# A change to a kernel

A Trainium2 kernel in raw Bass. Each change is traced through the code before it is run; then its result is given, and at the end why.

## The inputs

From the reference program:

~~~python
D_MODEL = 1024
BATCH = 1
SEQ = 256
DEPTH = 1
N_MEM = 256
SSD_EXPAND = 2
D_INNER = SSD_EXPAND * D_MODEL
SSD_HEAD_DIM = 64
SSD_HEADS = D_INNER // SSD_HEAD_DIM
SSD_GROUPS = 4
SSD_STATE = 128
CONV_WIDTH = 4
SSD_CHUNK = 128
XBC_DIM = D_INNER + 2 * SSD_GROUPS * SSD_STATE
MLA_HEADS = 16
QK_NOPE_DIM = 64
QK_ROPE_DIM = 32
QK_HEAD_DIM = QK_NOPE_DIM + QK_ROPE_DIM
V_HEAD_DIM = 64
Q_LORA_RANK = 384
KV_LORA_RANK = 256
ROPE_THETA = 10000.0
Q_BLOCK = 128
XA_HEADS = 4
XA_HEAD_DIM = D_MODEL // XA_HEADS
N_EXPERT_GROUPS = 4
EXPERTS_PER_GROUP = 8
N_EXPERTS = N_EXPERT_GROUPS * EXPERTS_PER_GROUP
TOP_K = 2
D_EXPERT = 256
RMS_EPS = 1e-6
IN_SPLITS = (D_INNER, XBC_DIM, SSD_HEADS, Q_LORA_RANK, KV_LORA_RANK, QK_ROPE_DIM, D_MODEL, D_MODEL)
IN_PROJ_DIM = D_INNER + XBC_DIM + SSD_HEADS + Q_LORA_RANK + KV_LORA_RANK + QK_ROPE_DIM + 2 * D_MODEL
PLE_DIM = 256
MIX_WIDTH = D_MODEL
HG_WIDTH = D_MODEL // 2
HG_HEADS = 4
HG_DK = HG_WIDTH // HG_HEADS
HG_CHUNK = 64
def setup_inputs(seed=0):
    out = dict(first_inputs(seed))
    for name, value in second_inputs(seed + 1).items():
        if name != "x":
            out[name + "_2"] = value
    return out
def setup_inputs(seed=0):
    import zlib
    import numpy as np
    out = dict(_drawn_inputs(seed))
    spreads = {}
    factors = {'ssd_norm': 3.183,
     'q_a_norm': 8.0,
     'kv_a_norm': 4.364,
     'norm_xattn': 5.792,
     'norm_mem': 3.575,
     'b_router_group': 22.523,
     'b_router_expert': 25.839,
     'hg_out_norm_2': 2.814,
     'norm_moe': 6.75,
     'sb_out_norm_2': 2.807}
    for name, (base, spread) in spreads.items():
        noise = np.random.default_rng([zlib.crc32(name.encode()), seed]).standard_normal(out[name].shape)
        drawn = base * np.exp(spread * noise) if base else spread * noise
        out[name] = jnp.asarray(drawn.astype(out[name].dtype))
    for name, factor in factors.items():
        out[name] = (out[name] * factor).astype(out[name].dtype)
    return out
~~~

## The kernel

This version passes the check below. Parts that the changes do not touch are left out, as marked.

~~~python
import numpy as np
import concourse.bass as bass
from concourse import mybir
F32 = mybir.dt.float32
F32R = mybir.dt.float32r
I32 = mybir.dt.int32
U8 = mybir.dt.uint8
ALU = mybir.AluOpType
ACT = mybir.ActivationFunctionType
AX = mybir.AxisListType
KB = 1024
NEG = -1.0e30
EPS = 1e-6
NRAW = 4
NSPL = 3
PIECE = 2048
CAP = 64
def flat(x):
    if x is None:
        return []
    if isinstance(x, list):
        return [t for y in x for t in flat(y)]
    return [x]
class Prog:
    ENGINES = ("pe", "act", "dve", "pool", "sp")
    def __init__(self, part):
        self.part = part
        self.q = {e: [] for e in self.ENGINES}
        self.held = {e: [] for e in self.ENGINES}
        self.end = {}
        self.count = {}
        self.table = self.TABLES[ACT.Ln if part in ("start", "end") else ACT.Silu]
        self.tables = {0: self.table}
    TABLES = {ACT.Ln: "natural_log_exp_and_others", ACT.Exp: "natural_log_exp_and_others",
              ACT.Silu: "silu_and_others", ACT.Sigmoid: "sigmoid_and_others", ACT.Sin: "silu_and_others"}
    def put(self, e, fn, after, chain=True):
        waits = flat(after) + self.held[e]
        self.held[e] = []
        if chain and e in ("act", "dve", "pool") and e in self.end:
            waits.append((e, self.end[e], self.part))
        self.end[e] = len(self.q[e])
        self.q[e].append((fn, waits, None))
        return e, len(self.q[e]) - 1, self.part
    def dma(self, out, in_, sem, after=None, eng="sp"):
        waits = flat(after) + self.held[eng]
        self.held[eng] = []
        self.count[sem] = self.count.get(sem, 0) + 16
        self.q[eng].append((lambda e: e.dma_start(out, in_), waits, sem))
        return "dma", sem, self.count[sem]
    def last(self):
        return [(e, self.end[e], self.part) for e in ("pe", "act", "dve", "pool") if e in self.end]
    def barrier(self):
        for e in ("pe", "act", "dve", "pool"):
            self.held[e] += [t for t in self.last() if t[0] != e]
    def act(self, out, in_, func, after=None, chain=True, **kw):
        table = self.TABLES.get(func, self.table)
        if table != self.table:
            self.table = self.tables[len(self.q["act"])] = table
        return self.put("act", lambda e: e.activation(out, in_, func, **kw), after, chain)
    def tt(self, out, a, b, op, after=None, chain=True):
        return self.put("dve", lambda e: e.tensor_tensor(out, a, b, op), after, chain)
    def ts(self, out, a, s1, s2, op0, op1=None, after=None):
        if op1 is None:
            return self.put("dve", lambda e: e.tensor_scalar(out, a, s1, None, op0), after)
        return self.put("dve", lambda e: e.tensor_scalar(out, a, s1, s2, op0, op1), after)
    def stt(self, out, a, s, b, op0, op1, after=None):
        return self.put("dve", lambda e: e.scalar_tensor_tensor(out=out, in0=a, scalar=s, in1=b, op0=op0, op1=op1), after)
    def red(self, out, a, op, after=None):
        return self.put("dve", lambda e: e.tensor_reduce(out, a, AX.X, op), after)
    def copy(self, out, a, after=None):
        return self.put("dve", lambda e: e.tensor_copy(out, a), after)
    def mm(self, out, lhsT, rhs, start=True, stop=True, after=None, loose=False):
        return self.put("pe", lambda e: e.matmul(out, lhsT, rhs, start=start, stop=stop, skip_group_check=loose), after)
    def tr(self, out, in_, ident, after=None):
        return self.put("pe", lambda e: e.transpose(out, in_, ident), after)
    def emit(self, nc, sems):
        need = {e: set() for e in self.ENGINES}
        plans = {}
        for e in self.ENGINES:
# ... lines 80 to 99 left out
            plans[e] = plan
        for e, n, _ in self.last():
            need[e].add(n)
        value = {}
# ... lines 104 to 108 left out
        def run(e, eng):
            for i, (fn, todo, sem) in enumerate(plans[e]):
# ... lines 111 to 120 left out
                elif i in need[e]:
                    ins.then_inc(sems[e + self.part], 1)
            for key, n, _ in self.last():
                eng.wait_ge(sems[key + self.part], value[key][n])
        return run
class Weights:
    def __init__(self, P, raw, hi, lo, seq):
        self.P, self.raw, self.hi, self.lo, self.seq = P, raw, hi, lo, seq
        self.base, self.slots = 0, len(hi)
        self.rec = []
        self.nload = self.nsplit = self.i = 0
        self.limit = len(seq) if seq is not None else 0
        self.split_tok, self.load_tok, self.free_tok = {}, {}, {}
    def _load(self, j):
        views, n = self.seq[j][:2]
        s = j % NRAW
        tok = None
        for off, a, b, v in views:
            dst = self.raw[s][:, off:off + a * b].rearrange("p (a b) -> p a b", a=a) if len(views) == 1 else None
            if dst is None:
                tot = sum(x[2] for x in views)
                dst = self.raw[s][:, 0:a * tot].rearrange("p (a b) -> p a b", a=a)[:, :, off:off + b]
            tok = self.P.dma(dst, v, f"w{s}", after=self.split_tok.get(j - NRAW))
        self.load_tok[j] = tok
    def _split(self, j):
        n, maps = self.seq[j][1:]
        s, d = j % NRAW, (j - self.base) % self.slots
        raw, hi, lo = self.raw[s], self.hi[d], self.lo[d]
        for dst, src in maps or [(lambda x: x[:, 0:n], lambda x: x[:, 0:n])]:
            t = self.P.act(dst(hi), src(raw), ACT.Copy, after=[self.load_tok[j], self.free_tok.get(j - self.slots)], chain=False)
            self.split_tok[j] = self.P.tt(dst(lo), src(raw), dst(hi).bitcast(F32), ALU.subtract,
                                          after=[t, self.load_tok[j], self.free_tok.get(j - self.slots)], chain=False)
    def preload(self):
        while self.nload < NRAW:
            self._load(self.nload)
            self.nload += 1
    def ahead(self):
        while self.nsplit < self.limit and self.nsplit < self.i + self.slots and \
                (self.nsplit < self.slots or self.nsplit - self.slots in self.free_tok):
            while self.nload < len(self.seq) and self.nload <= self.nsplit:
                self._load(self.nload)
                self.nload += 1
            self._split(self.nsplit)
            self.nsplit += 1
        while self.nload < len(self.seq) and self.nload - NRAW < self.nsplit:
            self._load(self.nload)
            self.nload += 1
# ... lines 168 to 189 left out
    def free(self, i, tok):
        self.free_tok[i] = tok
    def state(self):
        return self.nload, self.nsplit, self.i, dict(self.load_tok)
    def enter(self, P, state, limit, hi, lo):
        self.P, self.limit = P, limit
        self.nload, self.nsplit, self.i, load = state
        self.hi, self.lo, self.base, self.slots = hi, lo, self.i, len(hi)
        self.load_tok = dict(load)
        self.split_tok = {j: None for j in range(self.nsplit)}
        self.free_tok = {j: None for j in range(self.i)}
class Banks:
    def __init__(self, P, banks):
        self.P, self.banks, self.i = P, banks, 0
        self.tok = [None] * len(banks)
    def get(self, among=None):
        among = among or range(len(self.banks))
        among = list(among)
        b = among[self.i % len(among)]
        self.i += 1
        t, self.tok[b] = self.tok[b], None
        return b, self.banks[b], t
    def free(self, b, tok):
        self.tok[b] = flat(tok)
NCONST = 8
def constants():
# ... lines 216 to 233 left out
    for i in range(7):
        L = 2 << i
        same = (p[:, None] // L) == (p[None, :] // L)
        masks[:, i, :] = same & ((p[:, None] % L) < L // 2) & ((p[None, :] % L) >= L // 2)
    reset = np.tile((np.arange(1024) % 64 != 0).astype(np.float32)[None, :], (128, 1))
    slots = np.concatenate([np.tile(np.arange(256, dtype=np.float32)[None, :], (128, 1)),
                            (128 * np.arange(16)[None, :] + p[:, None]).astype(np.float32)], axis=1)
    return {"c_slots": slots, "c_mat": cst, "c_masks": masks.reshape(128, 7 * 128), "c_reset": reset}
def program(nc, I, out, parts, mem, seq, bounds, taps=None):
    P = parts["start"]
    W = Weights(P, mem["raw"], mem["hi"][:NSPL], mem["lo"][:NSPL], seq)
    W.limit = bounds[0]
    B = Banks(P, mem["ps"])
    ends = []
    def enter(name, state, limit, count, more=0):
        nonlocal P
        P = parts[name]
        P.count = dict(count)
        W.enter(P, state, limit, mem["hi"][:NSPL + more], mem["lo"][:NSPL + more])
        B.P = P
        B.tok = [None] * len(B.banks)
        busy[0] = None
    def tap(name, ap, after):
        if taps is not None:
            t = P.dma(taps[name], ap, "taps", after=after)
            for e in ("pe", "act", "dve"):
                P.held[e].append(t)
    def kp(v, kt):
        return v.rearrange("(k p) n -> p k n", p=128)
# ... lines 263 to 270 left out
    R = mem["R"]
# ... lines 272 to 316 left out
    def split(h, l, src, after):
        t = P.act(h, src, ACT.Copy, after=after)
        return P.tt(l, src, h.bitcast(F32), ALU.subtract, after=[t] + flat(after))
    busy = [None]
    def norm_steps(res, src, nt, D, gain, dst, after, ng=1):
        n, half = ng * nt, nt // 2 if nt % 4 == 0 else 0
        t = P.act(T8[:, 0:n, :], src[:, 0:n, :], ACT.Square, after=[after, busy[0]])
        for k in range(n):
            t_hg = P.act(T8b[:, k, :], src[:, k, :], ACT.Copy, after=[t_vec], scale=gain[:, k:k + 1])
        v = T8[:, 0:n, :].rearrange("p (g k) n -> p g k n", g=ng)
        if half:
            t = P.tt(v[:, :, 0:half, :], v[:, :, 0:half, :], v[:, :, half:nt, :], ALU.add, after=[t])
        yield
        b, ps, tf = B.get()
        m = half or nt
        for k in range(m):
            tm = P.mm(ps[:, 0:256 * ng], ones[:, :], v[:, :, k, :], k == 0, k == m - 1, after=[t, tf, t_ones])
        r = mem["rs"][:, 0:256 * ng]
        t = P.act(r, ps[:, 0:256 * ng], ACT.Ln, after=[tm, t_eps, busy[0]], scale=1.0 / D, bias=epsc)
        B.free(b, t)
        t = P.act(r, r, ACT.Exp, scale=-0.5)
        yield
        cuts = list(range(0, n, nt)) if ng > 1 else [0, n // 2] if n % 4 == 0 else [0]
        for k0, k1 in zip(cuts, cuts[1:] + [n]):
            g = k0 // nt
            t2 = P.tt(dst[:, k0:k1, :], T8b[:, k0:k1, :], r[:, 256 * g:256 * g + 256].unsqueeze(1).broadcast_to([128, k1 - k0, 256]),
                      ALU.mult, after=[t, t_hg])
            res.append((k0, k1, t2))
        busy[0] = t2
    def norm(*args):
        res = []
        finish(norm_steps(res, *args))
        return res
    class Ready(list):
        pass
    def norm_split_steps(ready, src, nt, D, gain, h, l, after, ng=1):
        res = []
        yield from norm_steps(res, src, nt, D, gain, T8b, after, ng)
        for k0, k1, t in res:
            busy[0] = split(h[:, k0:k1, :], l[:, k0:k1, :], T8b[:, k0:k1, :], [t])
            ready += [busy[0]] * (k1 - k0)
    def norm_split(*args):
        ready = Ready()
        finish(norm_split_steps(ready, *args))
        return ready
    def triple(ps, h, l, xh, xl, kt, first, last, after, k0=0, loose=False, hl=None):
        tiles = next((x for x in after if isinstance(x, Ready) and len(x) == kt), None)
        after = [x for x in after if x is not tiles]
        for k in range(kt):
            st, sp = first and k == 0, last and k == kt - 1
            t = tiles[k] if tiles else None
            P.mm(ps, h(k), xh(k), st, False, after=[after, t], loose=loose)
            P.mm(ps, h(k), xl(k), False, False, loose=loose)
            t = P.mm(ps, l(k), xh(k), False, sp, loose=loose)
        return t
    side = []
    def advance():
        if side:
            try:
                next(side[0])
            except StopIteration:
                side.pop(0)
    def finish(gen=None):
        if gen is not None:
            for _ in gen:
                pass
        while gen is None and side:
            advance()
    def linear(w, c0, ncol, xh, xl, kt, ready, evac, k_cols=256):
        for c in range(c0, c0 + ncol, k_cols):
            h, l, tw, i = W.next([(0, kt, k_cols, kp(w, kt)[:, :, c:c + k_cols])])
            b, ps, tf = B.get()
            nt = k_cols // 128
            for j in range(nt):
                t = triple(ps[:, 256 * j:256 * j + 256], lambda k: h[:, k, 128 * j:128 * j + 128],
                           lambda k: l[:, k, 128 * j:128 * j + 128], lambda k: xh[:, k, :], lambda k: xl[:, k, :],
                           kt, True, True, [tw, tf, ready])
            W.free(i, t)
            B.free(b, evac((c - c0) // 128, nt, ps[:, 0:256 * nt].rearrange("p (t n) -> p t n", t=nt), t))
            advance()
    def linear_tok(w, c0, ncol, xh, xl, kt, ready, evac):
        for c in range(c0, c0 + ncol, 256):
            h, l, tw, i = W.next([(0, kt, 256, kp(w, kt)[:, :, c:c + 256])])
            b, ps, tf = B.get()
            for j in range(2):
                t = triple(ps[:, 256 * j:256 * j + 256], lambda k: xh[:, k, 128 * j:128 * j + 128],
                           lambda k: xl[:, k, 128 * j:128 * j + 128], lambda k: h[:, k, :], lambda k: l[:, k, :],
                           kt, True, True, [tw, tf, ready])
            W.free(i, t)
            B.free(b, evac(c - c0, ps[:, :].rearrange("p (t n) -> p t n", t=2), t))
            advance()
    def transposes(dst, srcs, after):
        toks = []
        for g in range(0, len(srcs), 4):
            b, ps, tf = B.get()
            n = min(4, len(srcs) - g)
            for j in range(n):
                t = P.tr(ps[:, 128 * j:128 * j + 128], srcs[g + j], ident, after=[after, tf, t_id])
            t = P.copy(dst(g, n), ps[:, 0:128 * n].rearrange("p (a n) -> p a n", a=n), after=[t])
            B.free(b, t)
            toks.append(t)
        return toks[-1]
# ... lines 419 to 441 left out
    dtT, acT = R("dtT", [128, 256], F32, 20 * KB), R("acT", [128, 256], F32, 21 * KB)
    dtk = R("dtk", [128, 2, 2, 32], F32, 22 * KB)
    qa, ckv, kpe = R("qa", [128, 3, 256], F32, 10 * KB), R("ckv", [128, 2, 256], F32, 13 * KB), R("kpe", [128, 256], F32, 15 * KB)
    P.barrier()
    rep4 = [(lambda x: x[:, 0:1024].rearrange("p (k c d) -> p k c d", k=8, c=4),
             lambda x: x[:, 0:256].rearrange("p (k d) -> p k d", k=8).unsqueeze(2).broadcast_to([128, 8, 4, 32]))]
    h, l, tw, i = W.next([(0, 8, 32, kp(w_in, 8)[:, :, 5120:5152])], rep4, 1024)
    b, ps, tf = B.get()
# ... lines 450 to 452 left out
    s1, s2, s3 = T8[:, 4, :], T8[:, 5, :], T8[:, 6, :]
    t = P.ts(s1, ps[:, 0:256], dtb, None, ALU.add, after=[t, t_c])
    B.free(b, t)
    t = P.act(s2, s1, ACT.Abs, after=[t])
    t = P.act(s2, s2, ACT.Exp, after=[t], scale=-1.0)
    t = P.act(s3, s2, ACT.Ln, scale=1.0, bias=1.0)
    t_dt = P.stt(dtT[:, :], s1, 0.0, s3, ALU.max, ALU.add, after=[t])
    t = P.act(small[:, 3:4], alog, ACT.Exp, after=[t_c])
    t = P.ts(s1, dtT[:, :], small[:, 3:4], -1.0, ALU.mult, ALU.mult, after=[t])
    for c in range(2):
        t_ac = P.put("dve", lambda e, c=c: e.tensor_tensor_scan(
            acT[:, 128 * c:128 * c + 128], ones[:, 0:128], s1[:, 128 * c:128 * c + 128], 0.0, ALU.mult, ALU.add), [t_ones])
    dest = [(qa, 0), (qa, 1), (qa, 2), (ckv, 0), (ckv, 1)]
    def ev_lora(f, n, ps, t, base):
        for j in range(n):
            d, k = dest[base + j]
            t = P.copy(d[:, k, :], ps[:, j, :], after=[t])
        return t
# ... lines 471 to 483 left out
    for j, src in enumerate((dtT, acT)):
        for c in range(2):
            n = 2 * j + c
            t = P.tr(ps[:, 128 * n:128 * n + 128], src[:, 128 * c:128 * c + 128], ident, after=[tf, t_dt, t_ac])
    t_dtk = P.copy(dtk[:, :, :, :], ps[:, :].rearrange("p (a c n) -> p a c n", a=2, c=2)[:, :, :, 0:32], after=[t])
    B.free(b, t_dtk)
    tap("dtT", dtT[:, :], t_dtk)
    tap("acT", acT[:, :], t_dtk)
    for j in range(2):
        t_dsk = P.copy(dsk[64 * j:64 * j + 64, :],
# ... lines 494 to 496 left out
    t = P.copy(tmp, posi[:, :], after=[t_c, t_u])
    t = P.ts(ang, tmp, invf, None, ALU.mult)
    TWO = 2.0 * np.pi
    C1 = 6.28125
# ... lines 501 to 503 left out
    MAGIC = 12582912.0
    for i, shift in ((0, np.pi / 2), (1, 0.0)):
        P.ts(nn, ang, 1.0 / TWO, shift / TWO, ALU.mult, ALU.add)
        P.ts(nn, nn, MAGIC, MAGIC, ALU.add, ALU.subtract)
        P.stt(tmp, nn, -C1, ang, ALU.mult, ALU.add)
        P.stt(tmp, nn, -C2, tmp, ALU.mult, ALU.add)
        P.stt(tmp, nn, -C3, tmp, ALU.mult, ALU.add)
        P.ts(tmp, tmp, float(np.float32(shift)), None, ALU.add)
        P.ts(tmp, tmp, float(np.float32(3.1415925)), float(np.float32(-3.1415925)), ALU.min, ALU.max)
        t = P.copy(cs[:, i, :], tmp)
    t_cs = P.act(cs[:, :, :], cs[:, :, :], ACT.Sin, after=[t])
    tap("cs", cs[:, :, :], t_cs)
    BT, CT = R("BT", [128, 4, 256], F32, 0), R("CT", [128, 4, 256], F32, 4 * KB)
    xs = R("xs", [128, 16, 256], F32, 24 * KB)
    xdt = R("xdt", [128, 2, 2048], F32, 40 * KB)
    Btok = R("Btok", [128, 4, 128], F32, 8 * KB)
    cw, cb = col["conv_w"], col["conv_b"]
# ... lines 521 to 523 left out
    def ev_conv(ch, n, ps, t, put):
        toks = []
        for j in range(n):
            c = ch + j
            s = slot[0] % 4
            slot[0] += 1
            a = acc[:, s, :]
            t1 = P.act(a, ps[:, j, :], ACT.Identity, after=[t, t_vec, acc_tok[s]],
                       scale=cw[:, 72 + c:73 + c], bias=cb[:, c:c + 1])
            for k in range(3):
                sh = 3 - k
                t1 = P.stt(a[:, sh:256], ps[:, j, 0:256 - sh], cw[:, 24 * k + c:24 * k + c + 1], a[:, sh:256],
                           ALU.mult, ALU.add, after=[t1])
            t2 = P.act(put(c), a, ACT.Silu, after=[t1])
            acc_tok[s] = t2
            toks.append(t1)
        last_silu[0] = t2
        return toks
    last_silu = [None]
    linear(w_in, 4096, 1024, xh, xl, 8, t_u,
           lambda f, n, ps, t: ev_conv(16 + f, n, ps, t, lambda c: BT[:, c - 16, :] if c < 20 else CT[:, c - 20, :]))
    t_bc = last_silu[0]
    linear(w_in, 2048, 2048, xh, xl, 8, t_u, lambda f, n, ps, t: ev_conv(f, n, ps, t, lambda c: xs[:, c, :]))
    t_xs = last_silu[0]
    tap("BT", BT[:, :, :], t_bc)
    tap("xs", xs[:, :, :], t_xs)
    b, ps, tf = B.get()
    for g in range(4):
        t = P.tr(ps[:, 128 * g:128 * g + 128], BT[:, g, 0:128], ident, after=[t_bc, tf])
    t_btok = P.copy(Btok[:, :, :], ps[:, :].rearrange("p (a n) -> p a n", a=4), after=[t])
    B.free(b, t_btok)
    for c in range(2):
        for g in range(4):
            b, ps, tf = B.get()
            for j in range(4):
                t = P.tr(ps[:, 128 * j:128 * j + 128], xs[:, 4 * g + j, 128 * c:128 * c + 128], ident, after=[t_xs, tf])
            t_xdt = P.tt(xdt[:, c, 512 * g:512 * g + 512].rearrange("p (h d) -> p h d", d=64),
                         ps[:, :].rearrange("p (h d) -> p h d", d=64),
                         dtk[:, 0, c, 8 * g:8 * g + 8].unsqueeze(2).broadcast_to([128, 8, 64]), ALU.mult, after=[t, t_dtk])
            B.free(b, t_xdt)
    acb = R("acb", [128, 8, 256], F32, 56 * KB)
    M = R("M", [128, 2, 8, 128], F32, 64 * KB)
    CE = R("CE", [128, 8, 128], F32, 72 * KB)
    xw = R("xw", [128, 512], F32, 16 * KB)
    S0 = R("S0", [128, 512], F32, 18 * KB)
    dte = R("dte", [128, 8], F32, 23 * KB)
    CB = R("CB", [128, 2, 128], F32, 20 * KB)
    below = R("below", [128, 128], F32, 23 * KB + 512)
    P.ts(below[:, :], n_sl, 0.0, None, ALU.is_equal, after=[t_c])
    def ssd_steps():
        t_y = t_pe = None
        for g in range(4):
            for q in range(4):
                b, ps, tf = B.get()
                for j in range(2):
                    hd = 8 * g + 2 * q + j
                    t = P.mm(ps[:, 256 * j:256 * j + 256], ident[0:32, hd:hd + 1].broadcast_to([32, 128]), acT[0:32, :],
                             after=[t_ac, tf])
                t_acb = P.act(acb[:, 2 * q:2 * q + 2, :], ps[:, :].rearrange("p (a n) -> p a n", a=2), ACT.Copy,
                              after=[t, t_y])
                B.free(b, t_acb)
            b, ps, tf = B.get()
            for c in range(2):
                t = P.mm(ps[:, 128 * c:128 * c + 128], BT[:, g, 128 * c:128 * c + 128], CT[:, g, 128 * c:128 * c + 128],
                         after=[t_bc, tf])
            t_cb = P.tt(CB[:, :, :], ps[:, 0:256].rearrange("p (c n) -> p c n", c=2),
                        below[:, :].unsqueeze(1).broadcast_to([128, 2, 128]), ALU.mult, after=[t])
            B.free(b, t_cb)
            t = P.tt(dte[:, :], acb[:, :, 127], dtk[:, 1, 0, 8 * g:8 * g + 8], ALU.subtract, after=[t_acb, t_dtk])
            t_dte = P.act(dte[:, :], dte[:, :], ACT.Exp, after=[t])
            t_ce = P.act(CE[:, :, :], acb[:, :, 128:256], ACT.Exp, after=[t_pe])
            for c in range(2):
                for hl in range(8):
                    t_m = P.ts(M[:, c, hl, :], acb[:, hl, 128 * c:128 * c + 128], dtk[:, 1, c, 8 * g + hl:8 * g + hl + 1], 0.0,
                               ALU.subtract, ALU.min, after=[t_pe])
                P.act(M[:, c, :, :], M[:, c, :, :], ACT.Exp, after=[t_m])
                if c == 0:
                    t_xw = P.tt(xw[:, :].rearrange("p (h d) -> p h d", d=64),
                                xdt[:, 0, 512 * g:512 * g + 512].rearrange("p (h d) -> p h d", d=64),
                                dte[:, :].unsqueeze(2).broadcast_to([128, 8, 64]), ALU.mult, after=[t_dte, t_pe])
                    t_me0 = P.last()
            t_me = [t_me0, P.last()]
            for c in range(2):
                t_m = P.tt(M[:, c, :, :], M[:, c, :, :], CB[:, c, :].unsqueeze(1).broadcast_to([128, 8, 128]),
                           ALU.mult, after=[t_me[c]])
            t_ce = P.tt(CE[:, :, :], CE[:, :, :], CT[:, g, 128:256].unsqueeze(1).broadcast_to([128, 8, 128]), ALU.mult,
                        after=[t_ce, t_bc])
            yield
            b, ps, tf = B.get()
            t = P.mm(ps[:, :], Btok[:, g, :], xw[:, :], after=[t_xw, t_btok, tf])
            t_s0 = P.copy(S0[:, :], ps[:, :], after=[t, t_pe])
            B.free(b, t_s0)
            for q in range(4):
                b, ps, tf = B.get()
                for j in range(2):
                    hl = 2 * q + j
                    hd = 8 * g + hl
                    o = 64 * j
                    P.mm(ps[o:o + 64, 0:128], xdt[:, 0, 64 * hd:64 * hd + 64], M[:, 0, hl, :], after=[t_m, t_xdt, tf])
                    P.mm(ps[o:o + 64, 128:256], xdt[:, 1, 64 * hd:64 * hd + 64], M[:, 1, hl, :], True, False)
                    t_pe = P.mm(ps[o:o + 64, 128:256], S0[:, 64 * hl:64 * hl + 64], CE[:, hl, :], False, True,
                                after=[t_s0, t_ce])
                i = 4 * g + q
                t_y = P.stt(xs[:, i, :], xs[:, i, :], dsk[:, i:i + 1], ps[:, 0:256], ALU.mult, ALU.add, after=[t_pe, t_dsk])
                B.free(b, t_y)
            yield
        t_ys[0] = t_y
    t_sz = [None]
    def ev_z(f, n, ps, t):
        t_sz[0] = P.act((T8, T8b)[f // 8][:, f % 8:f % 8 + n, :], ps, ACT.Copy, after=[t, last_acc])
        return t_sz[0]
    t_ys = [None]
    last_acc = P.last()
    side.append(ssd_steps())
    advance()
    linear(w_in, 0, 2048, xh, xl, 8, t_u, ev_z)
    finish()
    YAh, YAl = R("YAh", [128, 16, 256], F32R, 40 * KB), R("YAl", [128, 16, 256], F32R, 56 * KB)
    t_ya = Ready()
    def ya_steps():
        t_z = []
        for g in range(2):
            sz = (T8, T8b)[g]
            t_z.append(P.act(sz[:, :, :], sz[:, :, :], ACT.Silu, after=[t_sz[0]]))
        for g in range(2):
            t = P.tt(xs[:, 8 * g:8 * g + 8, :], xs[:, 8 * g:8 * g + 8, :], (T8, T8b)[g][:, :, :], ALU.mult, after=[t_z[g], t_ys[0]])
        for g in range(0, 16, 8):
            yield from norm_split_steps(t_ya, xs[:, g:g + 8, :], 4, 512, col["ssd_norm"][:, g:g + 8],
                                        YAh[:, g:g + 8, :], YAl[:, g:g + 8, :], [t], 2)
    side.append(ya_steps())
    advance()
    G = R("G", [128, 8, 256], F32, 0)
    t_g = [None]
    def ev_gate(f, n, ps, t):
        t_g[0] = P.act(G[:, f:f + n, :], ps, ACT.Copy, after=[t, t_ys[0]])
        return t_g[0]
    linear(w_in, 5824, 1024, xh, xl, 8, t_u, ev_gate)
    def ev_ssd(f, n, ps, t):
        t_g[0] = P.tt(G[:, f:f + n, :], G[:, f:f + n, :], ps, ALU.mult, after=[t, t_g0])
        return t_g[0]
    finish()
    t_g0 = P.act(G[:, :, :], G[:, :, :], ACT.Sigmoid)
    linear(I["w_ssd_out"][0], 0, 1024, YAh, YAl, 16, t_ya, ev_ssd, k_cols=128)
    tap("G", G[:, :, :], t_g[0])
    t_gs = t_g[0]
    P.barrier()
    XCh, XCl = R("XCh", [128, 5, 256], F32R, 16 * KB), R("XCl", [128, 5, 256], F32R, 21 * KB)
    t1 = norm_split(qa, 3, 384, col["q_a_norm"], XCh[:, 0:3, :], XCl[:, 0:3, :], [t_lora])
    t_xc = norm_split(ckv, 2, 256, col["kv_a_norm"], XCh[:, 3:5, :], XCl[:, 3:5, :], [t_lora])
    qn, qp = R("qn", [128, 8, 256], F32, 26 * KB), R("qp", [128, 4, 256], F32, 34 * KB)
    kn, V = (R("kn", [128, 8, 256], F32, 38 * KB), T8b), R("V", [128, 2, 1024], F32, 46 * KB)
# ... lines 675 to 729 left out
    for hl in range(4):
# ... lines 731 to 740 left out
    SC = 96.0 ** -0.5
    t_pv = t_ptr = None
    nqk4 = n_qk.unsqueeze(1).broadcast_to([128, 4, 128])
    for g in range(4):
        b0, p0, f0 = B.get()
        bs = [B.get() for _ in range(2)]
        for hl in range(4):
# ... lines 748 to 755 left out
            t1 = P.mm(d1, qP[:, 128:256], kP[:, :], False, True)
        ta = P.stt(Pm0[:, :, :], p0[:, :].rearrange("p (a n) -> p a n", a=4), SC, nqk4, ALU.mult, ALU.add, after=[t0, t_ptr])
        B.free(b0, ta)
        for j in range(2):
            bb, pp, _ = bs[j]
            v = pp[:, :].rearrange("p (a n) -> p a n", a=2)
            P.ts(Pm1[:, 2 * j:2 * j + 2, 0:128], v[:, :, 0:128], SC, None, ALU.mult, after=[t1, t_ptr])
            ta = P.stt(Pm1[:, 2 * j:2 * j + 2, 128:256], v[:, :, 128:256], SC,
                       n_qk.unsqueeze(1).broadcast_to([128, 2, 128]), ALU.mult, ALU.add)
            B.free(bb, ta)
        P.red(sm[:, 0:4], Pm0[:, :, :], ALU.max)
        P.red(sm[:, 4:8], Pm1[:, :, :], ALU.max)
        t = P.ts(sm[:, 8:16], sm[:, 0:8], -1.0, None, ALU.mult)
        for hl in range(4):
            P.act(Pm0[:, hl, :], Pm0[:, hl, :], ACT.Exp, after=[t], bias=sm[:, 8 + hl:9 + hl], accum_out=sm[:, 16 + hl:17 + hl])
            t2 = P.act(Pm1[:, hl, :], Pm1[:, hl, :], ACT.Exp, bias=sm[:, 12 + hl:13 + hl], accum_out=sm[:, 20 + hl:21 + hl])
        P.put("dve", lambda e: e.reciprocal(sm[:, 24:32], sm[:, 16:24]), [t2])
        P.tt(Pm0[:, :, :], Pm0[:, :, :], sm[:, 24:28].unsqueeze(2).broadcast_to([128, 4, 128]), ALU.mult)
        t = P.tt(Pm1[:, :, :], Pm1[:, :, :], sm[:, 28:32].unsqueeze(2).broadcast_to([128, 4, 256]), ALU.mult)
        bt = [B.get() for _ in range(3)]
        for hl in range(4):
# ... lines 777 to 797 left out
    def ev_gate2(f, n, ps, t):
        t_g[0] = P.act(G2[:, f:f + n, :], ps, ACT.Sigmoid, after=[t])
        return t_g[0]
# ... lines 801 to 803 left out
    def ev_mla(f, n, ps, t):
        t = P.tt(G2[:, f:f + n, :], G2[:, f:f + n, :], ps, ALU.mult, after=[t, t_g0])
        P.tt(G[:, f:f + n, :], G[:, f:f + n, :], G2[:, f:f + n, :], ALU.add, after=[t_gs])
        t_g[0] = t_mx[0] = split(MXh[:, f:f + n, :], MXl[:, f:f + n, :], G[:, f:f + n, :], P.last())
        return t
    t_mx = [None]
    linear(I["w_mla_out"][0], 0, 1024, OAh, OAl, 8, t_oa, ev_mla)
    def ev_res(f, n, ps, t):
        t_g[0] = P.tt(H[:, f:f + n, :], H[:, f:f + n, :], ps, ALU.add, after=[t])
        return t_g[0]
# ... lines 814 to 817 left out
    memin, memT = R("memin", [128, 2, 1024], F32, 0), R("memT", [128, 8, 256], F32, 8 * KB)
    t_mem = P.dma(memin[:, :, :], I["mem"][0].rearrange("(t p) d -> p t d", p=128), "mem", after=P.last())
    for d0 in range(0, 8, 2):
        b, ps, tf = B.get()
# ... lines 822 to 832 left out
    def ev_to(dst):
        def ev(f, n, ps, t):
            t_g[0] = P.act(dst[:, f:f + n, :], ps, ACT.Copy, after=[t])
            return t_g[0]
        return ev
    def ev_tok(dst):
        def ev(c, ps, t):
            t_g[0] = P.act(dst[:, :, c:c + 256], ps, ACT.Copy, after=[t])
            return t_g[0]
        return ev
# ... lines 843 to 847 left out
    PXT = [R(f"PXT{j}", [128, 4, 256], F32, (24 + 4 * j) * KB) for j in range(2)]
    OXh, OXl = R("OXh", [128, 8, 256], F32R, 0), R("OXl", [128, 8, 256], F32R, 8 * KB)
    toks = []
    for j in range(2):
# ... lines 852 to 856 left out
        for r in range(2):
            t2 = P.ts(Px[j][:, 2 * r:2 * r + 2, :], bs[r][1][:, :].rearrange("p (a n) -> p a n", a=2), 1.0 / 16, None, ALU.mult, after=[t])
            B.free(bs[r][0], t2)
        sj = sm[:, 64 * j:64 * j + 64]
        P.red(sj[:, 0:4], Px[j][:, :, :], ALU.max)
        t = P.ts(sj[:, 8:12], sj[:, 0:4], -1.0, None, ALU.mult)
        for hd in range(4):
            t2 = P.act(Px[j][:, hd, :], Px[j][:, hd, :], ACT.Exp, after=[t], bias=sj[:, 8 + hd:9 + hd], accum_out=sj[:, 16 + hd:17 + hd])
        P.put("dve", lambda e, sj=sj: e.reciprocal(sj[:, 24:28], sj[:, 16:20]), [t2])
        toks.append(P.tt(Px[j][:, :, :], Px[j][:, :, :], sj[:, 24:28].unsqueeze(2).broadcast_to([128, 4, 256]), ALU.mult))
    for mj in range(2):
        for r in range(2):
# ... lines 869 to 898 left out
    t = P.tt(lg[:, :, 0:36], ps[:, 0:128].rearrange("p (a n) -> p a n", a=2)[:, :, 0:36],
             brt[:, 0:36].unsqueeze(1).broadcast_to([128, 2, 36]), ALU.add, after=[t, t_c])
    B.free(b, t)
    tap("lg", lg[:, :, 0:36], t)
    def first_of(dst, v, mx, n, s):
        P.ts(dst, v, mx, None, ALU.is_equal)
        P.ts(s, dst, -1000.0, 1000.0, ALU.mult, ALU.add)
        P.tt(s, s, iota[:, 0:n], ALU.add)
        P.red(rt[:, 255:256], s, ALU.min)
        return P.ts(dst, iota[:, 0:n], rt[:, 255:256], None, ALU.is_equal)
    slots = R("slots", [128, 272], F32, 38 * KB)
    flag = mem["flag"]
# ... lines 911 to 914 left out
    rk = R("rk", [128, 2, 64], F32, 3 * KB)
    t_slots = P.dma(slots[:, :], I["c_slots"], "slots", after=P.last())
    P.put("dve", lambda e: e.memset(comb[:, :, :], 0.0), None)
    P.tt(strict[:, :], ones[:, :], tri, ALU.subtract)
    for j in range(2):
        gl, el = lg[:, j, 0:4], lg[:, j, 4:36]
# ... lines 921 to 925 left out
        P.red(gm, gl, ALU.max)
        t = P.ts(ng, gm, -1.0, None, ALU.mult)
        t = P.act(e4, gl, ACT.Exp, after=[t], bias=ng, accum_out=gs)
        P.put("dve", lambda e, gw=gw, gs=gs: e.reciprocal(gw, gs), [t])
        first_of(og, gl, gm, 4, s4)
        P.tt(big, el.rearrange("p (g e) -> p g e", g=4), og.unsqueeze(2).broadcast_to([128, 4, 8]), ALU.mult)
        P.tt(ein, big[:, 0, :], big[:, 1, :], ALU.add)
        P.tt(ein, ein, big[:, 2, :], ALU.add)
        P.tt(ein, ein, big[:, 3, :], ALU.add)
        P.red(m1, ein, ALU.max)
        first_of(o1, ein, m1, 8, s8)
        P.ts(ea, o1, -3.0e38, None, ALU.mult)
        P.tt(ea, ein, ea, ALU.add)
        P.red(m2, ea, ALU.max)
        first_of(o2, ea, m2, 8, s8)
        t = P.tt(dl, m2, m1, ALU.subtract)
        t = P.act(w2, dl, ACT.Exp, after=[t])
        P.ts(dn, w2, 1.0, None, ALU.add, after=[t])
        P.put("dve", lambda e, w1=w1, dn=dn: e.reciprocal(w1, dn), None)
        P.tt(w1, w1, gw, ALU.mult)
        P.tt(w2, w2, w1, ALU.mult)
        for k, o in enumerate((o1, o2)):
            P.tt(ohs[:, j, k, :].rearrange("p (g e) -> p g e", g=4), o.unsqueeze(1).broadcast_to([128, 4, 8]),
                 og.unsqueeze(2).broadcast_to([128, 4, 8]), ALU.mult)
        P.ts(comb[:, j, 0:32], ohs[:, j, 0, :], w1, None, ALU.mult)
        P.stt(comb[:, j, 0:32], ohs[:, j, 1, :], w2, comb[:, j, 0:32], ALU.mult, ALU.add)
        t = P.tt(sel[:, j, :], ohs[:, j, 0, :], ohs[:, j, 1, :], ALU.add)
    b, ps, tf = B.get()
# ... lines 954 to 960 left out
    for j in range(2):
        t = P.stt(rk[:, j, 0:32], iota, 64.0, ps[:, 64 * j:64 * j + 32], ALU.mult, ALU.add)
        for k in range(2):
            P.tt(rk[:, j, 32:64], ohs[:, j, k, :], rk[:, j, 0:32], ALU.mult)
# ... lines 965 to 977 left out
    def gated(pfx, steps, xh, xl, ready, group):
# ... lines 979 to 986 left out
        def up(e):
            g, u, _, scale, ts = steps[e]
            res = []
            for w in (g, u):
# ... lines 991 to 1003 left out
            B.free(bu, t)
            if scale is not None:
                t = P.tt(hs[s][:, :, :], hs[s][:, :, :], scale.unsqueeze(1).broadcast_to([128, 2, 256]), ALU.mult, after=[ts])
            return split(ah[s][:, :, :], al[s][:, :, :], hs[s][:, :, :], [t, used[s]])
        def down(e, ta):
# ... lines 1009 to 1022 left out
        for e0 in range(0, n, group):
            for e in range(e0 + group, min(e0 + 2 * group, n)):
                ta[e] = up(e)
            for e in range(e0, min(e0 + group, n)):
                t = down(e, ta[e])
        return [y[:, :].rearrange("p (a n) -> p a n", a=2) for y in ybanks], t
    wg, wu, wd = I["w_exp_gate"][0], I["w_exp_up"][0], I["w_exp_down"][0]
    def add_y(ys, t):
        for j in range(4):
            P.tt(H[:, 2 * j:2 * j + 2, :], H[:, 2 * j:2 * j + 2, :], ys[j], ALU.add, after=[t])
    def dense():
        for q in range(16):
            b, ps, tf = B.get()
            for j in range(2):
                e = 2 * q + j
                t2 = P.mm(ps[:, 256 * j:256 * j + 256], ident[0:32, e:e + 1].broadcast_to([32, 128]), combT[0:32, :], after=[t, tf])
            t_cb = P.act(CBt[:, 2 * q:2 * q + 2, :], ps[:, :].rearrange("p (a n) -> p a n", a=2), ACT.Copy, after=[t2])
            B.free(b, t_cb)
        add_y(*gated("moe", [(wg[e], wu[e], wd[e], CBt[:, e, :], t_cb) for e in range(32)], XUh, XUl, None, 2))
    def sparse():
        XTh, XTl = R("XTh", [128, 2, 1024], F32R, 0), R("XTl", [128, 2, 1024], F32R, 8 * KB)
        Pg = [R(f"Pg{i}", [128, 2, 256], F32R, (16 + 2 * i) * KB) for i in range(2)]
        PT = [R(f"PT_{i}", [128, 256], F32R, (20 + i) * KB) for i in range(2)]
# ... lines 1046 to 1058 left out
        for i in range(4):
            o = 64 * (1 - i % 2)
            for x in (ah[i], al[i]):
                t_z = P.ts(x[:, :, o:o + 64], ones[:, 0:128].rearrange("p (a n) -> p a n", a=2), 0.0, None, ALU.mult,
                           after=[t_slots])
        for g in range(8):
            t_pg = P.ts(pg[:, g, :, :], comb[:, :, 32:34], -256.0 * g, None, ALU.add)
        for j in range(2):
            for q in range(2):
# ... lines 1068 to 1076 left out
        def gather(g):
            s = g % 2
            for j in range(2):
                P.ts(eq[j][:, :], iota256, pg[:, g, j, 0:1], None, ALU.is_equal)
                t = P.stt(Pg[s][:, j, :], iota256, pg[:, g, j, 1:2], eq[j][:, :], ALU.is_equal, ALU.add, after=used)
            yield
            b, ps, tf = B.get(range(4))
            for r in range(2):
# ... lines 1085 to 1093 left out
            for q in range(4):
                for x, X, eng in ((XTh, Xgh, "act"), (XTl, Xgl, "dve")):
# ... lines 1096 to 1107 left out
                    toks.append(t3)
                    yield
            ready[g] = toks
        def up(e):
# ... lines 1112 to 1121 left out
            t = P.act(x[r, :], ps[r, 0:256], ACT.Silu, after=[t, turned[p % 2]])
            t = P.stt(x[r, :], x[r, :], wsl[r, p:p + 1], ps[r, 256:512], ALU.mult, ALU.mult, after=[t, ready[g]])
            B.free(b, t)
            return t
        turned = [None, None]
        def turn(p, t):
# ... lines 1128 to 1135 left out
            for u, c in own:
                t3 = P.tt(al[u][:, :, c], v[:, :, c], ah[u][:, :, c].bitcast(F32), ALU.subtract, after=[t3, used[u]])
            B.free(b, t3)
            return t3
# ... lines 1140 to 1155 left out
        def leave(p, t):
            s = p % 2
            P.ts(eq[0][:, :], posrow[:, 0, :], sid[:, p:p + 1], None, ALU.is_equal)
            P.stt(PT[s][:, :], posrow[:, 1, :], sid[:, p:p + 1], eq[0][:, :], ALU.is_equal, ALU.add, after=[back[s]])
            for f in range(2):
                c = slice(512 * f, 512 * f + 512)
                td = split(Yh[s][:, c], Yl[s][:, c], dbanks[f][1][:, :], [t, back[s]])
                B.free(dbanks[f][0], td)
            return td
        def scatter(p, t):
            s = p % 2
            for d in range(8):
                ps = ybanks[d // 2][:, 256 * (d % 2):256 * (d % 2) + 256]
                c = slice(128 * d, 128 * d + 128)
                P.mm(ps, Yh[s][:, c], PT[s][:, :], p == 0 and d % 2 == 0, False, after=[t], loose=True)
                t2 = P.mm(ps, Yl[s][:, c], PT[s][:, :], False, p == 15, loose=True)
            back[s] = t2
            return t2
        def step():
            if not work:
                return
            try:
                next(work[0])
            except StopIteration:
                work.pop()
# ... lines 1181 to 1221 left out
    reset = R("reset", [128, 1024], F32, 70 * KB)
    t_reset = P.dma(reset[:, :], I["c_reset"], "reset", after=P.last())
    t_u2 = norm_split(H, 8, 1024, col["attn_pre_norm_2"], XUh[:, :, :], XUl[:, :, :], [t_h])
    w2 = I["w_in_2"][0]
# ... lines 1226 to 1229 left out
    def ev_f(dst, func):
        def ev(f, n, ps, t):
            t_g[0] = P.act(dst[:, f:f + n, :], ps, func, after=[t])
            return t_g[0]
        return ev
# ... lines 1235 to 1246 left out
    P.tt(lb[:, 0:4], gam[:, 0:4], gam[:, 4:8], ALU.max, after=[t_vec])
    P.tt(lb[:, 4:8], gam[:, 0:4], lb[:, 0:4], ALU.subtract)
    t = P.tt(lb[:, 8:12], gam[:, 4:8], lb[:, 0:4], ALU.subtract)
    t = P.act(lb[:, 12:20], lb[:, 4:12], ACT.Exp, after=[t])
    t = P.tt(lb[:, 20:24], lb[:, 12:16], lb[:, 16:20], ALU.add, after=[t])
    t = P.act(lb[:, 20:24], lb[:, 20:24], ACT.Ln, after=[t])
    P.tt(lb[:, 24:28], lb[:, 4:8], lb[:, 20:24], ALU.subtract, after=[t])
    t = P.tt(lb[:, 28:32], lb[:, 8:12], lb[:, 20:24], ALU.subtract)
    lA = lb[:, 24:28].unsqueeze(2).broadcast_to([128, 4, 256])
    lC = lb[:, 28:32].unsqueeze(2).broadcast_to([128, 4, 256])
    e1, e2, e3 = (R(f"he{j}", [128, 4, 256], F32, (28 + 4 * j) * KB) for j in range(3))
# ... lines 1258 to 1262 left out
    P.stt(a(e2), a(hz), 0.0, a(e1), ALU.min, ALU.subtract, after=[t])
# ... lines 1264 to 1271 left out
    P.tt(a(e3), a(e3), a(e2), ALU.add, after=[t])
# ... lines 1273 to 1287 left out
    for lv in range(8):
        L = 2 << lv
        m = L // 2
        X = Xs[lv % 2]
# ... lines 1292 to 1352 left out
    Z = R("Z", [128, 4, 384], F32, 36 * KB)
# ... lines 1354 to 1357 left out
        for hl in range(4):
# ... lines 1359 to 1371 left out
        for hl in range(4):
# ... lines 1373 to 1380 left out
        for hl in range(4):
# ... lines 1382 to 1392 left out
    def post(src, gain, after):
        for k0, k1, t in norm(src, 8, 1024, gain, T8b, after):
            busy[0] = t = P.tt(H[:, k0:k1, :], H[:, k0:k1, :], T8b[:, k0:k1, :], ALU.add)
        return t
# ... lines 1397 to 1423 left out
    def ev_ple(f, n, ps, t):
        t = P.tt(pg[:, f:f + n, :], pg[:, f:f + n, :], ps, ALU.mult, after=[t, t_pg])
        t_g[0] = P.tt(H[:, f:f + n, :], H[:, f:f + n, :], pg[:, f:f + n, :], ALU.add, after=[t_h])
        return t
# ... lines 1428 to 1439 left out
def build(nc, I, out, taps=None):
# ... lines 1441 to 1443 left out
    def sb(name, shape, dt, offset=None):
        n = 1
        for s in shape[1:]:
            n *= s
        n *= 1 if dt == U8 else 4
        if offset is None:
            offset = at[0]
            at[0] += (n + 63) // 64 * 64
        return nc.alloc_sbuf_tensor_at(name, shape, dt, offset=offset)
# ... lines 1453 to 1477 left out
    def R(name, shape, dt, offset):
        if name not in made:
            n = 4
            for s in shape[1:]:
                n *= s
            assert offset + n <= size, (name, offset + n, size)
            made[name] = sb(name, shape, dt, rbase + offset)
        return made[name]
    mem["R"] = R
    mem["posi"] = R("posi", [128, 256], I32, 18 * KB)
    mem["ps"] = [nc.alloc_psum_tensor(f"ps{i}", [128, 512], F32) for i in range(8)]
# ... lines 1489 to 1493 left out
    sems = {n: nc.alloc_semaphore(f"s_{n}") for n in [e + n for n in names for e in Prog.ENGINES[:4]] + sorted(total)}
    runs = {n: p.emit(nc, sems) for n, p in parts.items()}
    flag = mem["flag"]
    def run(name, e):
        runs["start"](name, e)
        most = e.value_load(flag[0:1, 0:1])
        with e.If(most > CAP):
            runs["dense"](name, e)
        with e.If(most <= CAP):
            runs["sparse"](name, e)
        runs["end"](name, e)
    with nc.Block() as block:
        @block.tensor
        def _(e):
            run("pe", e)
        @block.scalar
        def _(e):
            run("act", e)
        @block.vector
        def _(e):
            run("dve", e)
        @block.gpsimd
        def _(e):
            run("pool", e)
        @block.sync
        def _(e):
            run("sp", e)
            for n in ("out", "taps"):
                if n in total:
                    e.wait_ge(sems[n], total[n])
def kernel(**inputs):
    import concourse.bacc as bacc
    from concourse.bass_utils import run_bass_kernel_spmd
    nc = bacc.Bacc("TRN2", target_bir_lowering=False, num_devices=1)
    arrays = {f"in_{k}": np.ascontiguousarray(v) for k, v in inputs.items()}
    arrays.update({f"in_{k}": v for k, v in constants().items()})
    aps = {k[3:]: nc.dram_tensor(k, a.shape, mybir.dt.from_np(a.dtype), kind="ExternalInput").ap() for k, a in arrays.items()}
    out = nc.dram_tensor("out_0", (1, 256, 1024), F32, kind="ExternalOutput").ap()
    build(nc, aps, out)
    r = run_bass_kernel_spmd(nc, [arrays], core_ids=[0])
    return r.results[0]["out_0"]
~~~

## The check

Each version is built for the chip and then run in the instruction-level simulator with its race detector on. The run must end, and the outputs must be finite and agree with the reference within bounds. A version can fail by a data race, a semaphore race, a deadlock, NaN or inf, wrong values, a read of memory that it has not written, or a refusal by the build. The simulator fills memory that was never written with NaN and refuses most reads of bytes that still belong to an earlier tile.

## Change 1, to the kernel above

~~~diff
--- before.py
+++ after.py
@@ -569,6 +569,8 @@
     dte = R("dte", [128, 8], F32, 23 * KB)
     CB = R("CB", [128, 2, 128], F32, 20 * KB)
     below = R("below", [128, 128], F32, 23 * KB + 512)
+    nac = R("nac", [128, 2, 32], F32, 23 * KB + 64)
+    P.ts(nac[:, :, :], dtk[:, 1, :, :], -1.0, None, ALU.mult, after=[t_dtk])
     P.ts(below[:, :], n_sl, 0.0, None, ALU.is_equal, after=[t_c])
     def ssd_steps():
         t_y = t_pe = None
@@ -592,22 +594,18 @@
             t = P.tt(dte[:, :], acb[:, :, 127], dtk[:, 1, 0, 8 * g:8 * g + 8], ALU.subtract, after=[t_acb, t_dtk])
             t_dte = P.act(dte[:, :], dte[:, :], ACT.Exp, after=[t])
             t_ce = P.act(CE[:, :, :], acb[:, :, 128:256], ACT.Exp, after=[t_pe])
+            t_xw = P.tt(xw[:, :].rearrange("p (h d) -> p h d", d=64),
+                        xdt[:, 0, 512 * g:512 * g + 512].rearrange("p (h d) -> p h d", d=64),
+                        dte[:, :].unsqueeze(2).broadcast_to([128, 8, 64]), ALU.mult, after=[t_dte, t_pe])
             for c in range(2):
                 for hl in range(8):
-                    t_m = P.ts(M[:, c, hl, :], acb[:, hl, 128 * c:128 * c + 128], dtk[:, 1, c, 8 * g + hl:8 * g + hl + 1], 0.0,
-                               ALU.subtract, ALU.min, after=[t_pe])
-                P.act(M[:, c, :, :], M[:, c, :, :], ACT.Exp, after=[t_m])
-                if c == 0:
-                    t_xw = P.tt(xw[:, :].rearrange("p (h d) -> p h d", d=64),
-                                xdt[:, 0, 512 * g:512 * g + 512].rearrange("p (h d) -> p h d", d=64),
-                                dte[:, :].unsqueeze(2).broadcast_to([128, 8, 64]), ALU.mult, after=[t_dte, t_pe])
-                    t_me0 = P.last()
-            t_me = [t_me0, P.last()]
-            for c in range(2):
-                t_m = P.tt(M[:, c, :, :], M[:, c, :, :], CB[:, c, :].unsqueeze(1).broadcast_to([128, 8, 128]),
-                           ALU.mult, after=[t_me[c]])
+                    t_m = P.act(M[:, c, hl, :], acb[:, hl, 128 * c:128 * c + 128], ACT.Exp, after=[t_pe],
+                                bias=nac[:, c, 8 * g + hl:8 * g + hl + 1])
+                t_m = P.stt(M[:, c, :, :], M[:, c, :, :], 1.0, CB[:, c, :].unsqueeze(1).broadcast_to([128, 8, 128]),
+                            ALU.min, ALU.mult, after=[t_m])
             t_ce = P.tt(CE[:, :, :], CE[:, :, :], CT[:, g, 128:256].unsqueeze(1).broadcast_to([128, 8, 128]), ALU.mult,
                         after=[t_ce, t_bc])
+            yield
             yield
             b, ps, tf = B.get()
             t = P.mm(ps[:, :], Btok[:, g, :], xw[:, :], after=[t_xw, t_btok, tf])
@@ -626,7 +624,6 @@
                 i = 4 * g + q
                 t_y = P.stt(xs[:, i, :], xs[:, i, :], dsk[:, i:i + 1], ps[:, 0:256], ALU.mult, ALU.add, after=[t_pe, t_dsk])
                 B.free(b, t_y)
-            yield
         t_ys[0] = t_y
     t_sz = [None]
     def ev_z(f, n, ps, t):
~~~

### Trace

1. The diff, hunk by hunk.
 - Hunk 1 adds `nac`, [128, 2, 32] F32 at 23 KB + 64, written by one DVE `P.ts` from `dtk[:, 1]` times -1.
 - Hunk 2a moves the `xw` product ahead of the M loops, with the same operands and waits.
 - Hunk 2b replaces 16 DVE subtract/min ops and two wide ACT Exps with 16 ACT Exps of [128, 128] biased by `nac`. One `P.stt` per chunk then does min 1.0 and multiply by `CB`. The `t_me0`/`t_me` waits go.
 - Hunk 2c adds a second `yield` after the compute half. Hunk 3 drops the `yield` after the PE half.

2. Placement of `nac`. Its bytes per partition are 2*32*4 = 256, so it covers 23 KB + 64 to 23 KB + 320. `dte` covers 23 KB to 23 KB + 32. `below` starts at 23 KB + 512 and ends at 24 KB, where `xs` begins. `dtk` ends at 22 KB + 512. None of these overlap.

3. Is an earlier user of 23 KB still active when `nac` is written? Some temporaries' offsets are left out. The DVE queue has already run the `xdt` products. Those wait on PE transposes that wait on `t_xs`, the last conv Silu on ACT. So DVE stands behind the conv and rotary ACT work, and behind PE through those transposes. Its own older ops are ordered by the chain in `put`. That closes the reuse for the engine work shown.

4. Shapes. `dtk[:, 1, :, :]` is [128, 2, 32], as is `nac`. Its source is `dtk`, written by `t_dtk`, which the op names. Half 1 of `dtk` is `acT` transposed, so `nac[:, c, h]` holds minus the cumulative value for token p of chunk c. The bias slice `8 * g + hl` runs 0..7 for g = 0 and 24..31 for g = 3, always [128, 1], a legal per-partition pointer bias in SBUF. ACT computes func(in + bias), so the argument equals the removed subtraction.

5. Does ACT read `nac` before DVE has written it? The new Exp names only `[t_pe]`, which is None at g = 0. Earlier on ACT stands `t_dte = P.act(dte..., after=[t])`, where t is the DVE subtract into `dte`. On DVE the order is `nac`, `below`, `t_cb`, subtract, each chained to its predecessor. No weight split falls between them, because the first `advance()` follows directly. ACT chains `t_dte`, `t_ce`, then the first M Exp. The read is therefore ordered by `t_dte`.

6. M's first writer changes from DVE to ACT. Can an older DVE or PE access to 64..72 KB remain open? ACT at that point has waited, through `t_dte`, on a DVE op behind all previous DVE work. Through `t_acb` it has waited on PE matmuls issued after all earlier PE work, and the Trainium skill's TensorE page says matmuls complete in program order. Both are covered. For g = 1 the readers of the old M are the matmuls of g = 0, and `t_pe` names the last of them (q = 3, j = 1).

7. M within one group. For c = 0, eight Exps fill `M[:, 0]`, then `P.stt(..., after=[t_m])` names the eighth. ACT is strict FIFO and the ops are chained, so all eight are complete. For c = 1, ACT writes `M[:, 1]` while DVE may handle `M[:, 0]`; the bytes are disjoint (4 KB each). PE waits on the final `t_m`, the c = 1 stt, chained behind the c = 0 stt. The loss of `P.last()` leaves no producer unordered.

8. `CB` is written by DVE `t_cb` and read by the later stt on the same chain. The `CB` slice [128, 128] broadcasts to [128, 8, 128] and matches M. Both SBUF inputs start at partition 0, so the Trainium skill's two-quadrant hang does not apply. Scalar 1.0 is an immediate.

9. `xw` moved. It reads `dte` after `t_dte` and overwrites the old `xw` after `t_pe`, which follows the PE matmul that read it. `dte` is rewritten next group by DVE, after its DVE reader. `acb` is rewritten by ACT after `t_y`. Its readers are now ACT Exps ahead in the same queue and the DVE subtract ahead of `t_y`. All are ordered.

10. Generator count. Before, each group yielded twice, 8 in all. After, it is again 2 per group, 8 in all. The first `advance()` stops at g = 0's first yield and call 2 at the second. Call 3 runs PE of g = 0 and compute of g = 1; calls 5 and 7 repeat this. Call 9 runs PE of g = 3, sets `t_ys[0]` and is popped. `linear(w_in, 0, 2048)` gives 8 advances, so 1 + 8 = 9. `ev_z` and `ya_steps` see the same final tokens. Every bank is freed with its evacuation token before the next `get`, so the new rotation stays guarded. Tokens name only earlier instructions, hence no cycle.

11. Values. exp is monotone, so min(exp(x), 1) equals exp(min(x, 0)) up to the table's ULP error. At the diagonal x = 0 gives 1. Below the diagonal, where t < s, the mask is 0. Does exp overflow first? For t < s the argument is positive, the sum of `dt * exp(alog)` over up to 127 tokens. A mean product above about 0.7 passes 88 and yields inf. The old `ALU.min` with 0.0 stood before Exp and prevented that. The draws of `alog` and `dtb` are not in the inputs given, so overflow is possible but not shown.

12. If inf arises, the stt takes min(inf, 1) = 1 before the multiply, so 1 * 0 = 0 and no NaN follows. Inf would live only in masked elements of M, between ACT and the next DVE op. Outputs stay finite. The remaining exposure is a simulator that objects to an intermediate inf, which is not settled by the printed lines.

13. Weighing. No ordering, space, shape or count fault was found. The riskiest new access is ACT's bias read of `nac`, closed by `t_dte`'s wait on the DVE subtract. The only open risk is a transient inf in M, clamped by `ALU.min` with 1.0. The forecast is a pass, with E as the main alternative.

Verdict before the run: it passes the check (chance of passing: 69 in 100).

### Result

The version produced NaN or inf.

~~~text
NonfiniteError: dt.float32@acb_92_set+256:[[2048, 128], [1, 128]]_acted has 61 nonfinite elements, 0.372314453125%
~~~

## Trying a fix

Steps 11 and 12 found this: the 61 nonfinite elements come from the new M Exp. Width 128 at `acb` row step 2048, offset 256, is `hl` 1 of chunk 0. 61 of 16384 is 0.372314453125%. The clamp must precede `ACT.Exp`; a Relu on ACT supplies it.

~~~diff
--- before.py
+++ after.py
@@ -570,6 +570,4 @@
     CB = R("CB", [128, 2, 128], F32, 20 * KB)
     below = R("below", [128, 128], F32, 23 * KB + 512)
-    nac = R("nac", [128, 2, 32], F32, 23 * KB + 64)
-    P.ts(nac[:, :, :], dtk[:, 1, :, :], -1.0, None, ALU.mult, after=[t_dtk])
     P.ts(below[:, :], n_sl, 0.0, None, ALU.is_equal, after=[t_c])
     def ssd_steps():
@@ -600,6 +598,7 @@
             for c in range(2):
                 for hl in range(8):
-                    t_m = P.act(M[:, c, hl, :], acb[:, hl, 128 * c:128 * c + 128], ACT.Exp, after=[t_pe],
-                                bias=nac[:, c, 8 * g + hl:8 * g + hl + 1])
+                    P.act(M[:, c, hl, :], acb[:, hl, 128 * c:128 * c + 128], ACT.Relu, after=[t_pe],
+                          scale=-1.0, bias=dtk[:, 1, c, 8 * g + hl:8 * g + hl + 1])
+                t_m = P.act(M[:, c, :, :], M[:, c, :, :], ACT.Exp, scale=-1.0)
                 t_m = P.stt(M[:, c, :, :], M[:, c, :, :], 1.0, CB[:, c, :].unsqueeze(1).broadcast_to([128, 8, 128]),
                             ALU.min, ALU.mult, after=[t_m])
~~~

Relu of `dtk` minus `acb` is minus min(x, 0), so Exp with scale -1.0 sees no positive argument and gives the old factor. `dtk` is complete for ACT through `t_dte`, the in-place Exp is chained, and the stt waits on it. `nac` is no longer needed. The new risks are the simulator's Relu, which no printed line uses, and a fault in the changed yields that the inf hid. Both look small. Chance of passing: 88 in 100.

The patched version passed the check.

The run confirms that clamping before `ACT.Exp` removes the nonfinite values, and that the simulator handles `ACT.Relu`; the patched version was not run on a chip. This cures the overflow. It gives up `nac` and Exp as the biased operation, and adds one wide Exp per chunk on ACT. A DVE min between a biased Identity and the Exp would also serve. The kept `ALU.min` with 1.0 now has almost nothing to cap.

## Why change 1 failed

The message names the result of an activation that reads `acb`, so the check inspects that result where it is made, and a later min does not excuse an inf. Before the change, `ALU.min` with 0.0 kept the argument of Exp at or below 0.

On a chip (not run), the min caps +inf or a large finite value at 1 before the multiply, so likely only the checker objects. The Trainium skill's ScalarE page gives +Inf as Exp's result for input +Inf.

The trace in hindsight. Steps 11 and 12 found the mechanism, and step 13 then ranked it below a pass. Step 12 says "Outputs stay finite" and treats that as nearly sufficient, although the check lists NaN or inf as a failure of its own. It left the checker's view of an intermediate inf open, and step 13 still forecast a pass.

Step 11's arithmetic holds: 88.7 / 127 is about 0.7 per token. It set the risk aside because the draws of `alog` and `dtb` are not printed. The printed code still leaned towards overflow: the removed `ALU.min` with 0.0 guarded Exp alone, since `below` zeroes the same entries afterwards. The sum runs over a whole 128-token chunk for each of 32 heads, so a single head with a large rate suffices. Certainty needed the draws; a forecast of NaN or inf did not.

The ordering and generator counts in steps 5 to 10 hold, and the patched version passed with the moved `xw` product and the changed yields in place. The placement of `nac` was not tested by that run, since the patched version drops it. The trace named no second fault, and none appeared.

To carry over. When a clamp moves from the input of an Exp to its output, bound the unclamped argument over the masked entries too; a later min and a zero mask do not stop a checker that inspects the result of the Exp itself.
